# A change to a kernel

A Trainium2 kernel in Tile for eight cores. Each change is traced through the code before it is run; then its result is given, and at the end why.

## The inputs

From the reference program:

~~~python
D_MODEL = 2048
BATCH = 1
SEQ = 256
DEPTH = 1
CHUNK = 64
D_MIX = D_MODEL
HEAD_DIM = 128
LRU_HEADS = 6
D_LRU = LRU_HEADS * HEAD_DIM
CONV_A = 4
LRU_C = 8.0
CONV_GROUPS = 4
D_CONV = CONV_GROUPS * HEAD_DIM
CONV_B = 3
SB_HEADS = 6
D_SB = SB_HEADS * HEAD_DIM
Q_BLOCK = 128
IN_SPLIT_SIZES = (D_LRU, D_LRU, D_CONV, D_CONV, D_CONV, D_SB, D_SB, D_SB)
D_IN = 2 * D_LRU + 3 * D_CONV + 3 * D_SB
N_GROUPS = 4
EXPERTS_PER_GROUP = 8
N_EXPERTS = N_GROUPS * EXPERTS_PER_GROUP
TOP_K = 2
D_EXPERT = 512
ROW_BLOCK = 128
EPS = 1e-6
kernel_name = 'hymba_style_rglru_shortconv_stickbreak_hiermoe'
_drawn_inputs = setup_float32
def setup_float32(seed: int = 0) -> dict:
    key = jax.random.key(0)
    ks = jax.random.split(key, 24)
    f32 = jnp.float32
    nrm = lambda k, shape, sc: jax.random.normal(k, shape, f32) * sc
    u = jax.random.uniform(ks[9], (DEPTH, D_LRU), f32, minval=0.9, maxval=0.999)
    sig = u ** (1.0 / LRU_C)
    lam = jnp.log(sig) - jnp.log1p(-sig)
    return {
        'x': jax.random.normal(ks[0], (BATCH, SEQ, D_MODEL), f32),
        'norm_mix': 1.0 + nrm(ks[1], (DEPTH, D_MODEL), 0.1),
        'w_in': nrm(ks[2], (DEPTH, D_MODEL, D_IN), D_MODEL ** -0.5),
        'conv_a_w': nrm(ks[3], (DEPTH, CONV_A, D_LRU), CONV_A ** -0.5),
        'conv_a_b': nrm(ks[4], (DEPTH, D_LRU), 0.02),
        'lru_wa': nrm(ks[5], (DEPTH, LRU_HEADS, HEAD_DIM, HEAD_DIM), HEAD_DIM ** -0.5),
        'lru_ba': nrm(ks[6], (DEPTH, D_LRU), 0.02),
        'lru_wx': nrm(ks[7], (DEPTH, LRU_HEADS, HEAD_DIM, HEAD_DIM), HEAD_DIM ** -0.5),
        'lru_bx': nrm(ks[8], (DEPTH, D_LRU), 0.02),
        'lru_lam': lam,
        'conv_b_w': nrm(ks[10], (DEPTH, CONV_B, D_CONV), CONV_B ** -0.5),
        'q_norm': 1.0 + nrm(ks[11], (DEPTH, HEAD_DIM), 0.1),
        'k_norm': 1.0 + nrm(ks[12], (DEPTH, HEAD_DIM), 0.1),
        'mix_norm': 1.0 + nrm(ks[13], (DEPTH, D_MIX), 0.1),
        'w_out': nrm(ks[14], (DEPTH, D_MIX, D_MODEL), D_MIX ** -0.5),
        'norm_ffn': 1.0 + nrm(ks[15], (DEPTH, D_MODEL), 0.1),
        'w_router_group': nrm(ks[16], (DEPTH, D_MODEL, N_GROUPS), D_MODEL ** -0.5),
        'b_router_group': nrm(ks[17], (DEPTH, N_GROUPS), 0.01),
        'w_router_expert': nrm(ks[18], (DEPTH, D_MODEL, N_EXPERTS), D_MODEL ** -0.5),
        'b_router_expert': nrm(ks[19], (DEPTH, N_EXPERTS), 0.01),
        'w_gate': nrm(ks[20], (DEPTH, N_EXPERTS, D_MODEL, D_EXPERT), D_MODEL ** -0.5),
        'w_up': nrm(ks[21], (DEPTH, N_EXPERTS, D_MODEL, D_EXPERT), D_MODEL ** -0.5),
        'w_down': nrm(ks[22], (DEPTH, N_EXPERTS, D_EXPERT, D_MODEL), D_EXPERT ** -0.5),
    }
def setup_float32(seed=0):
    import zlib
    import numpy as np
    out = dict(_drawn_inputs(seed))
    spreads = {}
    factors = {'lru_ba': 8.0, 'lru_bx': 8.0, 'b_router_group': 8.0, 'b_router_expert': 4.225}
    for name, (base, spread) in spreads.items():
        noise = np.random.default_rng([zlib.crc32(name.encode()), seed]).standard_normal(out[name].shape)
        drawn = base * np.exp(spread * noise) if base else spread * noise
        out[name] = __import__('jax').numpy.asarray(drawn.astype(out[name].dtype))
    for name, factor in factors.items():
        out[name] = (out[name] * factor).astype(out[name].dtype)
    return out
def setup_inputs():
    return {k: jnp.asarray(v).astype(jnp.bfloat16) for k, v in setup_float32(0).items()}
~~~

## The kernel

This version passes the check below.

~~~python
import numpy as np
import concourse.bass as bass
from concourse import mybir
from concourse.libnrt import PhysicalAddress
from concourse.replica_groups import get_dma_mask_from_physical, logical_to_physical_core_id
BF = mybir.dt.bfloat16
F32 = mybir.dt.float32
F16 = mybir.dt.float16
ACT = mybir.ActivationFunctionType
OP = mybir.AluOpType
AX = mybir.AxisListType
EN = mybir.EngineType
GROUP = [list(range(8))]
D, T, C, CP = 2048, 256, 48, 64
EPS = 1e-6
NEG = -30000.0
def eight_engines(src, dst):
    mask = get_dma_mask_from_physical(src, dst)
    while mask.bit_count() > 8:
        mask &= mask - 1
    return mask
def input_shard_spec():
    eight = ("core_a", "core_b", "hbm")
    return {
        "w_gate": (None, eight, None, None),
        "w_up": (None, eight, None, None),
        "w_down": (None, eight, None, None),
        "w_out": (None, None, eight),
        "w_router_group": (None, eight, None),
        "w_router_expert": (None, eight, None),
    }
def kernel(tc, ins, outs):
    nc = tc.nc
    out = outs[0]
    V, S, P, G = nc.vector, nc.scalar, nc.tensor, nc.gpsimd
    def rows(ap, n):
        return ap.rearrange("(a b) -> a b", b=n)
    with tc.sbuf_pool(name="wp", bufs=9) as wp, tc.sbuf_pool(name="cp", bufs=1) as cp, tc.psum_pool(
        name="ps", bufs=4
    ) as ps:
        mxg = tc.sbuf_pool(name="mx", bufs=1)
        mx = tp = mxg.__enter__()
        def wslot(name):
            return wp.tile([128, 8192], BF, name=name, tag="w")
        def psa(shape, dt=F32, name="pa"):
            return ps.tile(shape, dt, name=name, tag="a")
        def psb(shape, dt=F32, name="pb"):
            return ps.tile(shape, dt, name=name, tag="b")
        order = tc.manual_schedule(engines={EN.PE, EN.Activation, EN.DVE, EN.Pool})
        order.__enter__()
        def within(v, hi):
            return nc.s_assert_within(v, 0, hi, skip_runtime_bounds_check_because="the core index is in range(8)")
        role, pids = {}, {}
        for eng, key in ((V, EN.DVE), (P, EN.PE), (G, EN.Pool), (S, EN.Activation)):
            pids[key] = eng.snap(eng.partition_id())
            role[key] = eng.snap(within(2 - pids[key] // 3, 2))
        tc.switch_hint(role, 3, "role")
        idb = cp.tile([128, 128], BF, name="idb")
        idh = cp.tile([128, 128], F16, name="idh")
        idf = cp.tile([128, 128], F32, name="idf")
        xh = wslot("xh")
        xt = xh[:, 0:4096].rearrange("p (t d) -> p t d", t=2)
        hT = xh[:, 4096:8192].bitcast(F16).rearrange("p (k t) -> p k t", k=16)
        for tt in range(2):
            for h in range(2):
                nc.sync.dma_start(out=xt[:, tt, h * 1024 : (h + 1) * 1024], in_=ins["x"][0, tt * 128 : (tt + 1) * 128, h * 1024 : (h + 1) * 1024])
        nm = cp.tile([16, 128], BF, name="nm")
        prm = cp.tile([26, 128], BF, name="prm")
        apid, gpid = pids[EN.Activation], pids[EN.Pool]
        spid = nc.sync.partition_id()
        sa, sb, so_ = spid // 3, spid // 6, (spid % 3) * 256
        offs = [
            so_ - sa * 3072 + sb * 4608 + 3072,
            so_ - sa * 3072 + sb * 4352 + 3840,
            so_ - sa * 1024 + 4608,
        ]
        offs = [within(o, 5376 - 256) for o in offs]
        winA, winB = wslot("winA"), wslot("winB")
        wv = [
            (winA if j < 2 else winB)[:, (j % 2) * 4096 : (j % 2 + 1) * 4096].rearrange("p (k c) -> p k c", k=16)
            for j in range(3)
        ]
        def win(j, h, eng, offs):
            eng.dma_start(
                out=wv[j][:, h * 8 : h * 8 + 8, :],
                in_=ins["w_in"][0, h * 1024 : h * 1024 + 1024, bass.ds(offs[j], 256)].rearrange("(k p) c -> p k c", p=128),
            )
        lw = mx.tile([128, 2, 2, 128], BF, name="lw")
        for j in range(2):
            win(j, 0, nc.sync, offs)
            win(j, 1, nc.sync, offs)
        wrb = mx.tile([128, 2, 36], BF, name="wrb")
        nc.sync.dma_start(out=wrb[:, :, 0:4], in_=ins["w_router_group"][0].rearrange("(p k) f -> p k f", p=128))
        nc.sync.dma_start(out=wrb[:, :, 4:36], in_=ins["w_router_expert"][0].rearrange("(p k) f -> p k f", p=128))
        nfo = mx.tile([128, 2], BF, name="nfo")
        nc.sync.dma_start(out=nfo[:], in_=ins["norm_ffn"][0, bass.ds(spid * 256, 256)].rearrange("(p k) -> p k", p=128))
        brw = cp.tile([1, 36], BF, name="brw")
        nc.sync.dma_start(out=brw[:, 0:4], in_=ins["b_router_group"][0:1, :])
        nc.sync.dma_start(out=brw[:, 4:36], in_=ins["b_router_expert"][0:1, :])
        prf = cp.tile([16, 128], BF, name="prf")
        nc.sync.dma_start(out=prf[:], in_=rows(ins["norm_ffn"][0, :], 128))
        wo = winB[:, 4096:8192].rearrange("p (c f) -> p c f", c=16)
        yg = mx.tile([128, 8, 512], F16, name="yg")
        w_out = ins["w_out"][0].rearrange("(c p) f -> p c f", p=128)
        for h in range(4):
            nc.sync.dma_start(out=wo[:, h * 4 : h * 4 + 4, :], in_=w_out[:, h * 4 : h * 4 + 4, :])
        stream = []
        def paced(o, i):
            ins_ = nc.sync.dma_start(out=o, in_=i)
            stream.append(ins_)
            if len(stream) > 4:
                tc.add_manual_dep(
                    ins_.ins,
                    stream[-5].ins.name,
                    mybir.DependencyInfo(mybir.DependencyClass.Sync, mybir.DependencyReason.DATA),
                    reason="pace",
                )
        first = {EN.SP: nc.sync.snap(within(1 - (spid + 7) // 8, 1))}
        gw, uw, dw = [], [], []
        for e in range(4):
            for lst, n in ((gw, "w_gate"), (uw, "w_up")):
                w = wslot(f"{n}{e}")
                wr = w[:].rearrange("p (k f) -> p k f", k=16)
                src = ins[n][0, e].rearrange("(k p) f -> p k f", p=128)
                for c in range(8):
                    paced(wr[:, c * 2 : c * 2 + 2, :], src[:, c * 2 : c * 2 + 2, :])
                lst.append(wr)
        for n in range(4):
            w = wslot(f"w_down{n}")
            wr = w[:].rearrange("p (e k f) -> p e k f", e=4, k=4)
            nh = 2 if n == 3 else 1
            for h in range(nh):
                w_ = 512 // nh
                for e in range(4):
                    src = ins["w_down"][0, e, :, n * 512 + h * w_ : n * 512 + (h + 1) * w_].rearrange("(k p) f -> p k f", p=128)
                    for c in range(2 // nh):
                        k0, k1 = c * 2 * nh, (c + 1) * 2 * nh
                        paced(wr[:, e, k0:k1, h * w_ : (h + 1) * w_], src[:, k0:k1, :])
            dw.append(wr)
        tc.switch_hint(first, 2, "store")
        onesb = cp.tile([128, 128], BF, name="onesb")
        nones = cp.tile([128, 128], BF, name="nones")
        epsT = cp.tile([128, 1], F32, name="epsT")
        tiny = cp.tile([128, 1], F32, name="tiny")
        tri = cp.tile([128, 128], BF, name="tri")
        negU = cp.tile([128, 128], BF, name="negU")
        nmT = cp.tile([128, 16], F32, name="nmT")
        ss = cp.tile([128, 2, 2], F32, name="ss")
        rst = cp.tile([128, 2], F32, name="rst")
        xres = mx.tile([128, 2, 256], BF, name="xres")
        xs = yg[:].rearrange("p a b -> p (a b)").rearrange("p (t d) -> p t d", t=2)
        def begin():
            nc.scalar.dma_start(out=nm[:], in_=rows(ins["norm_mix"][0, :], 128))
            S.preload_act_table_set("natural_log_exp_and_others")
            ao_ = (apid % 3) * 256
            nc.scalar.dma_start(out=prm[0:8, :], in_=ins["conv_a_w"][0, :, bass.ds(ao_, 256)].rearrange("k (h c) -> k h c", h=2))
            nc.scalar.dma_start(out=prm[8:10, :], in_=rows(ins["conv_a_b"][0, bass.ds(ao_, 256)], 128))
            G.memset(idh[:], 0.0)
            G.affine_select(out=idh[:], in_=idh[:], pattern=[[-1, 128]], compare_op=OP.not_equal, fill=1.0, base=0, channel_multiplier=1)
            ga_, gb_, go_ = gpid // 3, gpid // 6, (gpid % 3) * 256
            for i, n in enumerate(["lru_lam", "lru_ba", "lru_bx"]):
                nc.gpsimd.dma_start(out=prm[10 + 2 * i : 12 + 2 * i, :], in_=rows(ins[n][0, bass.ds(go_, 256)], 128))
            nc.gpsimd.dma_start(out=prm[16:22, :], in_=ins["conv_b_w"][0, :, bass.ds((gpid // 7) * 256, 256)].rearrange("k (h c) -> k h c", h=2))
            nc.gpsimd.dma_start(out=prm[22:23, :], in_=ins["q_norm"][0:1, :])
            nc.gpsimd.dma_start(out=prm[23:24, :], in_=ins["k_norm"][0:1, :])
            nc.gpsimd.dma_start(out=prm[24:26, :], in_=rows(ins["mix_norm"][0, bass.ds(within(go_ - ga_ * 1280 + gb_ * 2048 + 1280, 2048 - 256), 256)], 128))
            V.memset(onesb[:], 1.0)
            V.memset(nones[:], -1.0)
            V.memset(epsT[:], EPS)
            V.memset(tiny[:], 1e-19)
            V.tensor_copy(idb[:], idh[:])
            V.tensor_copy(idf[:], idh[:])
            G.affine_select(out=tri[:], in_=onesb[:], pattern=[[1, 128]], compare_op=OP.is_gt, fill=0.0, base=0, channel_multiplier=-1)
            G.affine_select(out=negU[:], in_=nones[:], pattern=[[-1, 128]], compare_op=OP.is_ge, fill=0.0, base=0, channel_multiplier=1)
            npT = psa([128, 16], BF, name="nmT_ps")
            P.transpose(npT[:], nm[:], idb[0:16, 0:16])
            V.tensor_copy(nmT[:], npT[:])
            for tt in range(2):
                for h in range(2):
                    S.activation(out=xs[:, tt, h * 1024 : (h + 1) * 1024], in_=xt[:, tt, h * 1024 : (h + 1) * 1024], func=ACT.Square, accum_out=ss[:, tt, h : h + 1])
                V.tensor_tensor(out=ss[:, tt, 0:1], in0=ss[:, tt, 0:1], in1=ss[:, tt, 1:2], op=OP.add)
                S.activation(out=rst[:, tt : tt + 1], in_=ss[:, tt, 0:1], func=ACT.Ln, scale=1.0 / D, bias=epsT[:])
                S.activation(out=rst[:, tt : tt + 1], in_=rst[:, tt : tt + 1], func=ACT.Exp, scale=-0.5)
                V.tensor_scalar(out=xs[:, tt, :], in0=xt[:, tt, :], scalar1=rst[:, tt : tt + 1], scalar2=None, op0=OP.mult)
            for q in range(8):
                tt, kq = q // 4, q % 4
                pt = (psa if q % 2 else psb)([128, 4, 128], F16, name="xT_ps")
                for kk in range(4):
                    P.transpose(pt[:, kk, :], xs[:, tt, (kq * 4 + kk) * 128 : (kq * 4 + kk + 1) * 128], idh[:])
                if q % 4 in (0, 1):
                    V.tensor_tensor(out=hT[:, kq * 4 : kq * 4 + 4, tt * 128 : (tt + 1) * 128], in0=pt[:], in1=nmT[:, kq * 4 : kq * 4 + 4].unsqueeze(2).to_broadcast([128, 4, 128]), op=OP.mult)
                else:
                    for kk in range(4):
                        S.activation(out=hT[:, kq * 4 + kk, tt * 128 : (tt + 1) * 128], in_=pt[:, kk, :], func=ACT.Copy, scale=nmT[:, kq * 4 + kk : kq * 4 + kk + 1])
        yn = mx.tile([128, 2 * T], F16, name="yn")
        def proj_ch(j, h):
            p_ = psb([128, T], name="proj_ps")
            for k in range(16):
                P.matmul(p_[:], lhsT=wv[j][:, k, h * 128 : (h + 1) * 128], rhs=hT[:, k, :], start=(k == 0), stop=(k == 15))
            return p_
        def proj_tok(p_, j, half):
            for tt in range(2):
                for k in range(half * 8, half * 8 + 8):
                    P.matmul(p_[:, tt, :], lhsT=hT[:, k, tt * 128 : (tt + 1) * 128], rhs=wv[j][:, k, :], start=(half == 0 and tt == 0 and k == 0), stop=(half == 1 and tt == 1 and k == 15), skip_group_check=True)
        def ptrans(pool):
            pT = psa([128, 26], BF, name="prmT_ps")
            P.transpose(pT[:], prm[:], idb[0:26, 0:26])
            pr_ = pool.tile([128, 26], F32, name="pr")
            V.tensor_copy(pr_[:], pT[:])
            return pr_
        def ynorm(pool, pr_, src, lny=None):
            ysq = pool.tile([128, 2, T], BF, name="ysq")
            lny = lny or pool.tile([128, 2, T], F32, name="lny")
            yss = [psa([128, T], name="yss_ps") for _ in range(2)]
            for s in range(2):
                S.activation(out=ysq[:, s, :], in_=src[s], func=ACT.Square)
                P.matmul(yss[s][:], lhsT=onesb[:], rhs=ysq[:, s, :], start=True, stop=True)
            for s in range(2):
                S.activation(out=lny[:, s, :], in_=yss[s][:], func=ACT.Ln, scale=1.0 / 128, bias=epsT[:])
                S.activation(out=lny[:, s, :], in_=lny[:, s, :], func=ACT.Exp, scale=-0.5)
                V.scalar_tensor_tensor(out=yn[:, s * T : (s + 1) * T], in0=src[s], scalar=pr_[:, 24 + s : 25 + s], in1=lny[:, s, :], op0=OP.mult, op1=OP.mult)
        begin()
        for arm in tc.Switch(role, 3, "role"):
            with tc.sbuf_pool(name=f"arm{arm}", bufs=1) as ap_:
                def t_(name, dt=F32, shape=(128, 2, T)):
                    return ap_.tile(list(shape), dt, name=name)
                if arm != 1:
                    po = within((gpid % 3) * 256 - (gpid // 3) * 1024 + 4608, 5376 - 256)
                    for h in range(2):
                        win(2, h, nc.gpsimd, {2: po})
                else:
                    hs = gpid % 3
                    for i, n in enumerate(["lru_wa", "lru_wx"]):
                        nc.gpsimd.dma_start(out=lw[:, i, :, :], in_=ins[n][0, bass.ds(within(hs * 2, 4), 2), :, :].rearrange("a i j -> i a j"))
                if arm == 2:
                    q_ps, k_ps, v_ps = (psb([128, 2, T], name="proj_ps") for _ in range(3))
                    ngm = t_("ngm", BF, (128, 128))
                    V.tensor_scalar(out=ngm[:], in0=tri[:], scalar1=-1.0, scalar2=-NEG, op0=OP.add, op1=OP.mult)
                    proj_tok(q_ps, 0, 0)
                    proj_tok(q_ps, 0, 1)
                    for tt in range(2):
                        for k in range(16):
                            P.matmul(k_ps[:, tt, :], lhsT=hT[:, k, tt * 128 : (tt + 1) * 128], rhs=wv[1][:, k, :], start=(tt == 0 and k == 0), stop=(tt == 1 and k == 15), skip_group_check=True)
                    def norm(nme, src, t0, t1):
                        n = t1 - t0
                        v4 = src[:, t0:t1, :].rearrange("p t (h c) -> p (t h) c", h=2)
                        sq = t_(f"{nme}sq{t0}", F32, (128, 2 * n, 128))
                        nr = t_(f"{nme}nr{t0}", F32, (128, n, 2))
                        nf = nr[:].rearrange("p t h -> p (t h)")
                        S.activation(out=sq[:], in_=v4, func=ACT.Square)
                        V.tensor_reduce(out=nf, in_=sq[:], axis=AX.X, op=OP.add)
                        S.activation(out=nr[:], in_=nr[:], func=ACT.Ln, scale=1.0 / 128, bias=epsT[:])
                        S.activation(out=nr[:], in_=nr[:], func=ACT.Exp, scale=-0.5)
                        sc = t_(f"{nme}sc{t0}", F16, (128, 2 * n, 128))
                        if n == 2:
                            V.tensor_tensor(out=sc[:], in0=v4, in1=nf.unsqueeze(2).to_broadcast([128, 4, 128]), op=OP.mult)
                        else:
                            V.tensor_scalar(out=sc[:, 0, :], in0=v4[:, 0, :], scalar1=nf[:, 0:1], scalar2=None, op0=OP.mult)
                            S.activation(out=sc[:, 1, :], in_=v4[:, 1, :], func=ACT.Copy, scale=nf[:, 1:2])
                        return sc
                    def flip(dst, sc, t0):
                        for t in range(sc.shape[1] // 2):
                            for h in range(2):
                                P.transpose(dst[:, h, (t0 + t) * 128 : (t0 + t + 1) * 128], sc[:, t * 2 + h, :], idh[:])
                    qn, kn = t_("qT", F16), t_("kT", F16)
                    qs = norm("q", q_ps, 0, 2)
                    k0 = norm("k", k_ps, 0, 1)
                    pr = ptrans(ap_)
                    gqk = t_("gqk", F32, (128, 1))
                    V.scalar_tensor_tensor(out=gqk[:], in0=pr[:, 22:23], scalar=float(128.0**-0.5), in1=pr[:, 23:24], op0=OP.mult, op1=OP.mult)
                    tq, tk = psa([128, 2, T], F16, name="qT_ps"), psa([128, 2, T], F16, name="kT_ps")
                    flip(tq, qs, 0)
                    V.tensor_scalar(out=qn[:], in0=tq[:], scalar1=gqk[:], scalar2=None, op0=OP.mult)
                    flip(tk, k0, 0)
                    k1 = norm("k", k_ps, 1, 2)
                    proj_tok(v_ps, 2, 0)
                    flip(tk, k1, 1)
                    S.activation(out=kn[:, 0, :], in_=tk[:, 0, :], func=ACT.Copy)
                    V.tensor_copy(kn[:, 1, :], tk[:, 1, :])
                    mm = lambda o, l, r, st=False, sp=False: P.matmul(o, lhsT=l, rhs=r, start=st, stop=sp, skip_group_check=True)
                    Zs, az, L, W = [], [], [], []
                    for h in range(2):
                        Z = psa([128, 384], name="Z_ps")
                        mm(Z[:, 0:128], idb[:], ngm[:], st=True)
                        mm(Z[:, 256:384], idb[:], ngm[:])
                        mm(Z[:, 0:256], kn[:, h, 0:128], qn[:, h, :])
                        mm(Z[:, 256:384], kn[:, h, 128:256], qn[:, h, 128:256])
                        Zs.append(Z)
                        az.append(t_(f"az{h}", F32, (128, 384)))
                        L.append(t_(f"L{h}", F16, (128, 384)))
                        W.append(t_(f"W{h}", F16, (128, 384)))
                    S.activation(out=az[0][:], in_=Zs[0][:], func=ACT.Abs)
                    S.activation(out=az[1][:], in_=Zs[1][:], func=ACT.Abs)
                    proj_tok(v_ps, 2, 1)
                    for h in range(2):
                        S.activation(out=az[h][:], in_=az[h][:], func=ACT.Exp, scale=-1.0)
                        S.activation(out=az[h][:], in_=az[h][:], func=ACT.Ln, bias=1.0)
                        V.scalar_tensor_tensor(out=L[h][:], in0=Zs[h][:], scalar=0.0, in1=az[h][:], op0=OP.max, op1=OP.add)
                    vt = t_("vt", F16)
                    V.tensor_copy(vt[:], v_ps[:])
                    for h in range(2):
                        Z = Zs[h]
                        mm(Z[:, 0:256], negU[:], L[h][:, 0:256])
                        mm(Z[:, 128:256], nones[:], L[h][:, 256:384])
                        mm(Z[:, 256:384], negU[:], L[h][:, 256:384], sp=True)
                        S.activation(out=W[h][:], in_=Z[:], func=ACT.Exp)
                    ysrc = []
                    for h in range(2):
                        yc = psb([128, T], name="yc_ps")
                        mm(yc[:], vt[:, 0, h * 128 : (h + 1) * 128], W[h][:, 0:256], st=True)
                        mm(yc[:, 128:256], vt[:, 1, h * 128 : (h + 1) * 128], W[h][:, 256:384], sp=True)
                        ysrc.append(yc[:])
                    ynorm(ap_, pr, ysrc)
                elif arm == 1:
                    xpad = t_("xpad", F16, (128, 2, 4 + T))
                    V.memset(xpad[:, :, 0:4], 0.0)
                    xa_ps = [proj_ch(0, h) for h in range(2)]
                    pr = ptrans(ap_)
                    col = lambda i: pr[:, i : i + 1]
                    spl, spn, sp8 = t_("spl", F32, (128, 2)), t_("spn", F32, (128, 2)), t_("sp8", F32, (128, 2, 2))
                    lam = pr[:, 10:12]
                    S.activation(out=spl[:], in_=lam, func=ACT.Abs)
                    S.activation(out=spl[:], in_=spl[:], func=ACT.Exp, scale=-1.0)
                    S.activation(out=spl[:], in_=spl[:], func=ACT.Ln, bias=1.0)
                    S.preload_act_table_set("sigmoid_and_others")
                    dg = t_("dg", BF, (128, 4, 2, 128))
                    for k in range(4):
                        for h in range(2):
                            V.tensor_scalar(out=dg[:, k, h, :], in0=idb[:], scalar1=col(2 * k + h), scalar2=None, op0=OP.mult)
                    V.tensor_scalar(out=spn[:], in0=lam, scalar1=-1.0, scalar2=0.0, op0=OP.mult, op1=OP.max)
                    V.tensor_tensor(out=spl[:], in0=spl[:], in1=spn[:], op=OP.add)
                    V.tensor_scalar(out=sp8[:, 0, :], in0=spl[:], scalar1=8.0, scalar2=None, op0=OP.mult)
                    V.tensor_scalar(out=sp8[:, 1, :], in0=spl[:], scalar1=-8.0, scalar2=None, op0=OP.mult)
                    ga_ps = [proj_ch(1, 0)]
                    for h in range(2):
                        V.tensor_copy(xpad[:, h, 4:], xa_ps[h][:])
                    xac, xab = t_("xac"), t_("xab", F16)
                    g2, tg = t_("g2"), t_("tg")
                    r_, i_, th = t_("r_"), t_("i_"), t_("th")
                    cps = []
                    for h in range(2):
                        cps.append(psa([128, T], name="conv_ps"))
                        for k in range(4):
                            P.matmul(cps[h][:], lhsT=dg[:, k, h, :], rhs=xpad[:, h, 1 + k : 1 + k + T], start=(k == 0), stop=(k == 3))
                        S.activation(out=xab[:, h, :], in_=cps[h][:], func=ACT.Identity, bias=col(8 + h))
                    gps = []
                    for h in range(2):
                        gp = psa([128, 2, T], name="gate_ps")
                        for i in range(2):
                            P.matmul(gp[:, i, :], lhsT=lw[:, i, h, :], rhs=xab[:, h, :], start=True, stop=True)
                        gps.append(gp)
                        S.activation(out=r_[:, h, :], in_=gp[:, 0, :], func=ACT.Sigmoid, bias=col(12 + h))
                        S.activation(out=th[:, h, :], in_=r_[:, h, :], func=ACT.Tanh, scale=sp8[:, 0, h : h + 1])
                    ga_ps.append(proj_ch(1, 1))
                    for h in range(2):
                        V.tensor_scalar(out=xac[:, h, :], in0=cps[h][:], scalar1=col(8 + h), scalar2=None, op0=OP.add)
                        S.activation(out=i_[:, h, :], in_=gps[h][:, 1, :], func=ACT.Sigmoid, bias=col(14 + h))
                    for h in range(2):
                        S.activation(out=g2[:, h, :], in_=ga_ps[h][:], func=ACT.Square)
                        V.scalar_tensor_tensor(out=g2[:, h, :], in0=g2[:, h, :], scalar=1.0 / 0.044715, in1=ga_ps[h][:], op0=OP.add, op1=OP.mult)
                    for h in range(2):
                        S.activation(out=tg[:, h, :], in_=g2[:, h, :], func=ACT.Tanh, scale=0.7978845608028654 * 0.044715)
                    S.preload_act_table_set("natural_log_exp_and_others")
                    a_, l1, l2, hh = r_, t_("l1"), th, g2
                    for h in range(2):
                        G.tensor_tensor(out=i_[:, h, :], in0=i_[:, h, :], in1=xac[:, h, :], op=OP.mult)
                        V.scalar_tensor_tensor(out=tg[:, h, :], in0=tg[:, h, :], scalar=1.0, in1=ga_ps[h][:], op0=OP.add, op1=OP.mult)
                    for h in range(2):
                        S.activation(out=l1[:, h, :], in_=th[:, h, :], func=ACT.Ln, scale=2.0, bias=tiny[:])
                        S.activation(out=l2[:, h, :], in_=th[:, h, :], func=ACT.Ln, bias=1.0)
                        V.tensor_tensor(out=l1[:, h, :], in0=l1[:, h, :], in1=l2[:, h, :], op=OP.subtract)
                    for h in range(2):
                        S.activation(out=a_[:, h, :], in_=r_[:, h, :], func=ACT.Exp, scale=sp8[:, 1, h : h + 1])
                        S.activation(out=l1[:, h, :], in_=l1[:, h, :], func=ACT.Exp, scale=0.5)
                        V.tensor_tensor(out=l1[:, h, :], in0=l1[:, h, :], in1=i_[:, h, :], op=OP.mult)
                        V.tensor_tensor_scan(out=hh[:, h, :], data0=a_[:, h, :], data1=l1[:, h, :], initial=0.0, op0=OP.mult, op1=OP.add)
                        V.scalar_tensor_tensor(out=hh[:, h, :], in0=tg[:, h, :], scalar=0.5, in1=hh[:, h, :], op0=OP.mult, op1=OP.mult)
                    ynorm(ap_, pr, [hh[:, 0, :], hh[:, 1, :]], l1)
                else:
                    cg, cpad, ca = t_("cg"), t_("cpad", F32, (128, 2, 2 + T)), t_("ca")
                    V.memset(cpad[:, :, 0:2], 0.0)
                    b_ps = [proj_ch(0, h) for h in range(2)]
                    pr = ptrans(ap_)
                    c_ps = [psa([128, T], name="proj_c") for h in range(2)]
                    for h in range(2):
                        for k in range(16):
                            P.matmul(c_ps[h][:], lhsT=wv[1][:, k, h * 128 : (h + 1) * 128], rhs=hT[:, k, :], start=(k == 0), stop=(k == 15))
                        S.activation(out=cg[:, h, :], in_=c_ps[h][:], func=ACT.Copy)
                    x_ps = [proj_ch(2, h) for h in range(2)]
                    for s in range(2):
                        V.tensor_tensor(out=cpad[:, s, 2:], in0=x_ps[s][:], in1=cg[:, s, :], op=OP.mult)
                        S.activation(out=ca[:, s, :], in_=cpad[:, s, 0:T], func=ACT.Copy, scale=pr[:, 16 + s : 17 + s])
                        for k in range(1, 3):
                            V.scalar_tensor_tensor(out=ca[:, s, :], in0=cpad[:, s, k : k + T], scalar=pr[:, 16 + 2 * k + s : 17 + 2 * k + s], in1=ca[:, s, :], op0=OP.mult, op1=OP.add)
                        V.tensor_tensor(out=ca[:, s, :], in0=ca[:, s, :], in1=b_ps[s][:], op=OP.mult)
                    ynorm(ap_, pr, [ca[:, 0, :], ca[:, 1, :]], cg)
        def exchange(o, i, **pat):
            with tc.collective(replica_groups=GROUP, shared_outs=[o], sems=1) as cc:
                (rv,) = cc.sems
                inc = cc.remote_dma_broadcast_einops(o, i, remote_sem=rv, **pat)
                cc.wait_inc(rv, inc, acquire=[o])
        vpid = nc.vector.partition_id()
        id8 = cp.tile([128, 128], BF, name="id8")
        V.tensor_scalar(out=id8[:], in0=idf[:], scalar1=0.125, scalar2=None, op0=OP.mult)
        sel = cp.tile([128, 16], BF, name="sel")
        with nc.allow_low_precision(reason="0/1 values"):
            V.tensor_reduce(out=sel[:], in_=idf[:].rearrange("p (r a) -> p a r", a=16), axis=AX.X, op=OP.add)
        iot = cp.tile([128, C], F32, name="iot")
        G.iota(iot[:], pattern=[[1, C]], base=0, channel_multiplier=0, allow_small_or_imprecise_dtypes=True)
        Sw = cp.tile([128, 2, 4, CP], BF, name="Sw")
        G.memset(Sw[:], 0.0)
        vpid = pids[EN.DVE]
        V.tensor_copy(xres[:], xt[:, :, bass.ds(vpid * 256, 256)])
        wr = mx.tile([128, 2, 36], F32, name="wr")
        V.tensor_tensor(out=wr[:], in0=wrb[:], in1=nfo[:].unsqueeze(2).to_broadcast([128, 2, 36]), op=OP.mult)
        hid = []
        for e in range(4):
            h = cp.tile([128, 4, CP], BF, name=f"hid{e}")
            G.memset(h[:], 0.0)
            hid.append(h)
        exchange(yg[:], yn[:], repeat="R p f -> S p R f")
        x2f = mx.tile([128, 2, 256], F32, name="x2f")
        x2m = cp.tile([128, 2, 256], BF, name="x2m")
        lgm = cp.tile([128, 2, 37], F32, name="lgm")
        xT2p = psa([128, 4, 128], name="x2T_ps")
        j2 = mx.tile([128, T], F32, name="j2")
        for tt in range(2):
            px = psb([128, 256], name="x2_ps")
            for c in range(16):
                r, s = c // 2, c % 2
                ct = 10 + c if r < 3 else 2 * (r - 3) + s
                P.matmul(px[:], lhsT=yg[:, r, s * T + tt * 128 : s * T + (tt + 1) * 128], rhs=wo[:, ct, :], start=(c == 0), stop=(c == 15))
            V.tensor_tensor(out=x2f[:, tt, :], in0=px[:], in1=xres[:, tt, :], op=OP.add)
            S.activation(out=x2m[:, tt, :], in_=x2f[:, tt, :], func=ACT.Copy)
        for tt in range(2):
            for kk in range(2):
                P.transpose(xT2p[:, tt * 2 + kk, :], x2f[:, tt, :].rearrange("p (c k) -> p k c", k=2)[:, kk, :], idf[:])
            S.activation(out=j2[:], in_=x2f[:, tt, :], func=ACT.Square, accum_out=lgm[:, tt, 36:37])
        x2T = mx.tile([128, 4, 128], F32, name="x2T")
        V.tensor_copy(x2T[:], xT2p[:])
        lp = psa([128, 2, 36], name="lg_ps")
        for tt in range(2):
            for kk in range(2):
                P.matmul(lp[:, tt, :], lhsT=x2T[:, tt * 2 + kk, :], rhs=wr[:, kk, :], start=(kk == 0), stop=(kk == 1))
        V.tensor_copy(lgm[:, :, 0:36], lp[:])
        npF = psa([128, 16], BF, name="nfT_ps")
        P.transpose(npF[:], prf[:], idb[0:16, 0:16])
        nfT = cp.tile([128, 16], F32, name="nfT")
        V.tensor_copy(nfT[:], npF[:])
        bps = psa([128, 36], name="br_ps")
        P.matmul(bps[:], lhsT=onesb[0:1, :], rhs=brw[:], start=True, stop=True)
        brt = cp.tile([128, 36], F32, name="brt")
        V.tensor_copy(brt[:], bps[:])
        x2g = cp.tile([128, 8, 512], BF, name="x2g")
        lgg = cp.tile([128, 8, 74], F32, name="lgg")
        with tc.collective(replica_groups=GROUP, shared_outs=[x2g[:], lgg[:]], sems=2) as cc:
            s0, s1 = cc.sems
            i0 = cc.remote_dma_broadcast_einops(x2g[:], x2m[:].rearrange("p a b -> p (a b)"), remote_sem=s0, repeat="R p f -> S p R f")
            i1 = cc.remote_dma_broadcast_einops(lgg[:], lgm[:].rearrange("p a b -> p (a b)"), remote_sem=s1, repeat="R p f -> S p R f")
            cc.wait_inc(s0, i0, acquire=[x2g[:]])
            cc.wait_inc(s1, i1, acquire=[lgg[:]])
        x2v = x2g[:].rearrange("p r (t f) -> p t r f", t=2)
        lg = cp.tile([128, 2, 37], F32, name="lg")
        V.tensor_reduce(out=lg[:].rearrange("p a b -> p (a b)"), in_=lgg[:].rearrange("p r f -> p f r"), axis=AX.X, op=OP.add)
        rs2 = cp.tile([128, 2], F32, name="rs2")
        S.activation(out=rs2[:], in_=lg[:, :, 36], func=ACT.Ln, scale=1.0 / D, bias=epsT[:])
        S.activation(out=rs2[:], in_=rs2[:], func=ACT.Exp, scale=-0.5)
        lo = cp.tile([128, 2, 36], F32, name="lo")
        for tt in range(2):
            V.scalar_tensor_tensor(out=lo[:, tt, :], in0=lg[:, tt, 0:36], scalar=rs2[:, tt : tt + 1], in1=brt[:], op0=OP.mult, op1=OP.add)
        gm = cp.tile([128, 2], F32, name="gm")
        V.tensor_reduce(out=gm[:], in_=lo[:, :, 0:4], axis=AX.X, op=OP.max)
        gs = cp.tile([128, 2, 4], F32, name="gs")
        V.tensor_tensor(out=gs[:], in0=lo[:, :, 0:4], in1=gm[:].unsqueeze(2).to_broadcast([128, 2, 4]), op=OP.subtract)
        gk = cp.tile([128, 2, 4], F32, name="gk")
        V.tensor_scalar(out=gk[:], in0=gs[:], scalar1=0.0, scalar2=-1.0, op0=OP.is_ge, op1=OP.add)
        S.activation(out=gs[:], in_=gs[:], func=ACT.Exp)
        den = cp.tile([128, 2], F32, name="den")
        V.tensor_reduce(out=den[:], in_=gs[:], axis=AX.X, op=OP.add)
        le = cp.tile([128, 2, 32], F32, name="le")
        for tt in range(2):
            V.scalar_tensor_tensor(
                out=le[:, tt, :].rearrange("p (g e) -> p g e", g=4),
                in0=gk[:, tt, :].unsqueeze(2).to_broadcast([128, 4, 8]),
                scalar=1e30,
                in1=lo[:, tt, 4:36].rearrange("p (g e) -> p g e", g=4),
                op0=OP.mult,
                op1=OP.add,
            )
        m8 = cp.tile([128, 2, 8], F32, name="m8")
        for tt in range(2):
            V.max(out=m8[:, tt, :], in_=le[:, tt, :])
        st = cp.tile([128, 2, 32], F32, name="st")
        V.tensor_tensor(out=st[:], in0=le[:], in1=m8[:, :, 1:2].to_broadcast([128, 2, 32]), op=OP.is_ge)
        V.tensor_tensor(out=le[:], in0=le[:], in1=m8[:, :, 0:1].to_broadcast([128, 2, 32]), op=OP.subtract)
        S.activation(out=le[:], in_=le[:], func=ACT.Exp)
        V.tensor_tensor(out=le[:], in0=le[:], in1=st[:], op=OP.mult)
        e2 = cp.tile([128, 2], F32, name="e2")
        V.tensor_reduce(out=e2[:], in_=le[:], axis=AX.X, op=OP.add)
        V.tensor_tensor(out=e2[:], in0=e2[:], in1=den[:], op=OP.mult)
        V.reciprocal(e2[:], e2[:])
        so = cp.tile([128, 2, 4], F32, name="so")
        V.tensor_copy(so[:], st[:, :, bass.ds(vpid * 4, 4)])
        sob = cp.tile([128, 2, 4], BF, name="sob")
        V.tensor_copy(sob[:], so[:])
        go = cp.tile([128, 2, 4], F32, name="go")
        V.tensor_tensor(out=go[:], in0=le[:, :, bass.ds(vpid * 4, 4)], in1=e2[:].unsqueeze(2).to_broadcast([128, 2, 4]), op=OP.mult)
        pp = psa([128, 2, 4], name="pos_ps")
        P.matmul(pp[:, 0, :], lhsT=tri[:], rhs=sob[:, 0, :], start=True, stop=True)
        P.matmul(pp[:, 1, :], lhsT=tri[:], rhs=sob[:, 1, :], start=True, stop=False)
        P.matmul(pp[:, 1, :], lhsT=onesb[:], rhs=sob[:, 0, :], start=False, stop=True)
        pos = cp.tile([128, 2, 4], F32, name="pos")
        V.scalar_tensor_tensor(out=pos[:], in0=so[:], scalar=-1000.0, in1=pp[:], op0=OP.mult, op1=OP.add)
        V.tensor_scalar(out=pos[:], in0=pos[:], scalar1=1000.0, scalar2=None, op0=OP.add)
        Dg = cp.tile([128, 2, 4, C], BF, name="Dg")
        Sg = cp.tile([128, 2, 4 * C], BF, name="Sg")
        V.tensor_tensor(out=Dg[:].rearrange("p t e c -> p (t e) c"), in0=iot[:].unsqueeze(1).to_broadcast([128, 8, C]), in1=pos[:].rearrange("p t e -> p (t e)").unsqueeze(2).to_broadcast([128, 8, C]), op=OP.subtract)
        for tt in range(2):
            V.tensor_scalar(out=Sg[:, tt, :], in0=Dg[:, tt, :, :].rearrange("p e c -> p (e c)"), scalar1=0.0, scalar2=rs2[:, tt : tt + 1], op0=OP.is_equal, op1=OP.mult)
        mxg.__exit__(None, None, None)
        lateg = tc.sbuf_pool(name="late", bufs=2, reuse_waits="tile")
        lp_ = tp = lateg.__enter__()
        xe = lp_.tile([128, 16, 4 * C], BF, name="xe", bufs=1)
        for k2 in range(8):
            gx = (psa if k2 % 2 else psb)([128, 2, 4 * C], name="gx_ps")
            for kk in range(2):
                k = k2 * 2 + kk
                for tt in range(2):
                    P.matmul(
                        gx[:, kk, :],
                        lhsT=x2g[:, k // 2, tt * 256 + (k % 2) * 128 : tt * 256 + (k % 2) * 128 + 128],
                        rhs=Sg[:, tt, :],
                        start=(tt == 0),
                        stop=(tt == 1),
                    )
            if k2 % 2:
                V.tensor_tensor(out=xe[:, k2 * 2 : k2 * 2 + 2, :], in0=gx[:], in1=nfT[:, k2 * 2 : k2 * 2 + 2].unsqueeze(2).to_broadcast([128, 2, 4 * C]), op=OP.mult)
            else:
                for kk in range(2):
                    S.activation(out=xe[:, k2 * 2 + kk, :], in_=gx[:, kk, :], func=ACT.Copy, scale=nfT[:, k2 * 2 + kk : k2 * 2 + kk + 1])
        S.preload_act_table_set("silu_and_others")
        for e in range(4):
            h = hid[e]
            gu = psb([128, 8, C], name="gu_ps")
            for half, wt in ((0, gw[e]), (1, uw[e])):
                for k in range(16):
                    for m in range(4):
                        P.matmul(
                            gu[:, half * 4 + m, :],
                            lhsT=wt[:, k, m * 128 : (m + 1) * 128],
                            rhs=xe[:, k, e * C : (e + 1) * C],
                            start=(half == 0 and k == 0 and m == 0),
                            stop=(half == 1 and k == 15),
                            skip_group_check=True,
                        )
            sg = tp.tile([128, 4, C], F32, name="sg", tag="sg")
            S.activation(out=sg[:], in_=gu[:, 0:4, :], func=ACT.Silu)
            V.tensor_tensor(out=h[:, :, 0:C], in0=sg[:], in1=gu[:, 4:8, :], op=OP.mult)
            if e == 1:
                V.scalar_tensor_tensor(out=Sw[:, :, :, 0:C], in0=Dg[:], scalar=0.0, in1=go[:].unsqueeze(3).to_broadcast([128, 2, 4, C]), op0=OP.is_equal, op1=OP.mult)
            if e == 2:
                pw = psa([128, 4, 128], BF, name="pw_ps")
                for pair in range(2):
                    for tt in range(2):
                        P.transpose(pw[:, pair * 2 + tt, :], Sw[:, tt, pair * 2 : pair * 2 + 2, :].rearrange("p e c -> p (e c)"), idb[:])
                Pw = cp.tile([128, 4, 128], BF, name="Pw")
                V.tensor_copy(Pw[:], pw[:])
        chunks = [(0, 0, 512), (1, 0, 512), (2, 0, 512), (3, 0, 256), (3, 256, 256)]
        last = len(chunks) - 1
        def down(i, pair):
            n, c0, w = chunks[i]
            yr = tp.tile([128, w], BF, name=f"yr{pair}", tag=f"yr{pair}")
            od = psb([128, w], name="od_ps")
            for j in range(2):
                e = pair * 2 + j
                for hk in range(4):
                    P.matmul(od[64 * j : 64 * j + 64, :], lhsT=hid[e][:, hk, :], rhs=dw[n][:, e, hk, c0 : c0 + w], start=(hk == 0), stop=(hk == 3), skip_group_check=True)
            if pair == 0 or i == last:
                V.tensor_copy(yr[:], od[:])
            else:
                S.copy(yr[:], od[:])
            return yr
        def combine(i, pcs, pair, yr, stop):
            for tt in range(2):
                P.matmul(pcs[tt][:], lhsT=Pw[:, pair * 2 + tt, :], rhs=yr[:], start=False, stop=stop)
        def residual(i):
            n, c0, w = chunks[i]
            pcs = [psa([128, w], name="pc_ps") for _ in range(2)]
            for tt in range(2):
                r0 = n * 2 + c0 // 256
                P.matmul(pcs[tt][:], lhsT=id8[:], rhs=x2v[:, tt, r0 : r0 + w // 256, :], start=True, stop=False)
            return pcs
        pieces = [(0, 512), (512, 1024), (1536, 256), (1792, 256)]
        where = [(0, 0), (1, 0), (1, 512), (2, 0), (3, 0)]
        parts = [lp_.tile([128, 2, w], BF, name=f"part{x}", bufs=1) for x, (_, w) in enumerate(pieces)]
        def leave(i, pcs):
            x, c = where[i]
            V.tensor_copy(parts[x][:, 0, c : c + chunks[i][2]], pcs[0][:])
            S.copy(parts[x][:, 1, c : c + chunks[i][2]], pcs[1][:])
        def produce(i):
            y0 = down(i, 0)
            pcs = residual(i)
            y1 = down(i, 1)
            combine(i, pcs, 0, y0, False)
            combine(i, pcs, 1, y1, True)
            leave(i, pcs)
        def total(x):
            w = pieces[x][1]
            if x == 1:
                fin = xe[0:16].rearrange("p a b -> p (a b)")[:, 0 : 2 * w].rearrange("p (t f) -> p t f", t=2)
            else:
                fin = tp.tile([16, 2, w], BF, name=f"fin{x}", bufs=1)[:]
            for c in range(0, w, 512):
                for tt in range(2):
                    n = min(512, w - c)
                    pf = psa([16, n], name="pf_ps")
                    P.matmul(pf[:], lhsT=sel[:], rhs=rcvs[x][:, tt, c : c + n], start=True, stop=True)
                    if tt == 0:
                        V.tensor_copy(fin[:, tt, c : c + n], pf[:])
                    else:
                        S.copy(fin[:, tt, c : c + n], pf[:])
            return fin
        rcvs = [lp_.tile([128, 2, w], BF, name=f"rcv{x}", bufs=1) for x, (_, w) in enumerate(pieces)]
        obs = [lp_.tile([128, 2, w], BF, name=f"ob{x}", bufs=1) for x, (_, w) in enumerate(pieces)]
        with tc.collective(replica_groups=GROUP, shared_outs=[t[:] for t in rcvs + obs], sems=3 * len(pieces)) as cc:
            sems = cc.sems
            def scatter(x, after=None):
                inc = cc.remote_dma_broadcast_einops(rcvs[x][:], parts[x][:], remote_sem=sems[2 * x], rearrange="R (S a) t f -> S (R a) t f")
                if after is not None:
                    tc.add_manual_dep(
                        cc.last_trigger.ins,
                        after.ins.name,
                        mybir.DependencyInfo(mybir.DependencyClass.Sync, mybir.DependencyReason.DATA),
                        reason="behind the weights",
                    )
                cc.wait_inc(sems[2 * x], inc, acquire=[rcvs[x][:]])
            def gather(x):
                fin = total(x)
                for arm in tc.SwitchCoreId([EN.Pool], n=128):
                    r = arm.logical % 8
                    to = PhysicalAddress.from_phys(logical_to_physical_core_id(arm.logical - r))
                    mask = eight_engines(arm.pa.phys, to.phys)
                    sent = sems[2 * len(pieces) + x]
                    cc.remote_dma(
                        obs[x][r * 16 : r * 16 + 16],
                        fin,
                        remote_sem=sems[2 * x + 1],
                        pid=to.pnc,
                        routing_id=to.rid,
                        dma_engine_mask=mask,
                        local_sem=sent,
                    )
                    cc.wait_inc(sent, mask.bit_count(), acquire_for_writing=[fin], block_collective=x == len(pieces) - 1)
                    if r == 0:
                        cc.wait_inc(sems[2 * x + 1], 8 * mask.bit_count(), acquire=[obs[x][:]])
            def store(x):
                c, w = pieces[x]
                nc.sync.dma_start(out=out[0, :, c : c + w].rearrange("(t p) f -> p t f", p=128), in_=obs[x][:])
            late = stream[-4]
            produce(0)
            scatter(0)
            produce(1)
            gather(0)
            produce(2)
            scatter(1, late)
            produce(3)
            scatter(2, late)
            y0 = down(last, 0)
            pcs = residual(last)
            combine(last, pcs, 0, y0, False)
            y1 = down(last, 1)
            combine(last, pcs, 1, y1, True)
            leave(last, pcs)
            scatter(3, late)
            gather(1)
            gather(2)
            gather(3)
            for arm in tc.Switch(first, 2, "store"):
                if arm == 1:
                    for x in range(len(pieces)):
                        store(x)
        lateg.__exit__(None, None, None)
        order.__exit__(None, None, None)
~~~

## The check

Each version is built for the chip and then run in the instruction-level simulator with its race detector on. The run must end, and the outputs must be finite and agree with the reference within bounds. A version can fail by a data race, a semaphore race, a deadlock, NaN or inf, wrong values, a read of memory that it has not written, or a refusal by the build. The simulator fills memory that was never written with NaN and refuses most reads of bytes that still belong to an earlier tile. Tile gives a tile its slot at its first write; tiles of one tag take their slots in the order in which the code first writes them, while other ready work may be reordered; a deadlock over slots is found when the kernel is built.

## Change 1, to the kernel above

~~~diff
--- before.py
+++ after.py
@@ -590,8 +590,8 @@
                 r0 = n * 2 + c0 // 256
                 P.matmul(pcs[tt][:], lhsT=id8[:], rhs=x2v[:, tt, r0 : r0 + w // 256, :], start=True, stop=False)
             return pcs
-        pieces = [(0, 512), (512, 1024), (1536, 256), (1792, 256)]
-        where = [(0, 0), (1, 0), (1, 512), (2, 0), (3, 0)]
+        pieces = [(0, 512), (512, 512), (1024, 512), (1536, 256), (1792, 256)]
+        where = [(i, 0) for i in range(5)]
         parts = [lp_.tile([128, 2, w], BF, name=f"part{x}", bufs=1) for x, (_, w) in enumerate(pieces)]
         def leave(i, pcs):
             x, c = where[i]
@@ -660,24 +660,27 @@
             produce(0)
             scatter(0)
             produce(1)
+            scatter(1)
             gather(0)
+            store(0)
             produce(2)
-            scatter(1, late)
+            scatter(2, late)
+            gather(1)
+            store(1)
             produce(3)
-            scatter(2, late)
+            scatter(3, late)
             y0 = down(last, 0)
             pcs = residual(last)
             combine(last, pcs, 0, y0, False)
             y1 = down(last, 1)
             combine(last, pcs, 1, y1, True)
             leave(last, pcs)
-            scatter(3, late)
-            gather(1)
-            gather(2)
-            gather(3)
+            scatter(4, late)
+            for x in range(2, 5):
+                gather(x)
             for arm in tc.Switch(first, 2, "store"):
                 if arm == 1:
-                    for x in range(len(pieces)):
+                    for x in range(2, 5):
                         store(x)
         lateg.__exit__(None, None, None)
         order.__exit__(None, None, None)
~~~

### Trace

1. The diff, hunk by hunk.
   - Hunk 1: `pieces` goes from four to five entries: columns 0, 512, 1024 (512 wide each), then 1536 and 1792 (256 wide each). `where` becomes `(i, 0)`. The tiles `part{x}`, `rcv{x}`, `ob{x}` and `fin{x}` and the count `sems=3 * len(pieces)` follow.
   - Hunk 2: `scatter(1)` moves before `gather(0)` and has no `late`. `store(0)` and `store(1)` appear as plain calls. `gather(1)` moves before `produce(3)`. The scatters of pieces 2, 3 and 4 carry `late`. The final Switch stores only x = 2, 3, 4.

2. Indices of `leave`. For i = 0, `where[0] = (0, 0)` and chunk width 512 fills `parts[0]`, which is [128, 2, 512]. For i = 2, (2, 0) with width 512 fills `parts[2]`. For i = 4, (4, 0) with width 256 fills `parts[4]`. The output columns are 0–512, 512–1024, 1024–1536, 1536–1792 and 1792–2048, each matching its chunk. Coverage is complete.

3. Semaphores. There are now 15. Scatter x uses `sems[2 * x]`: 0, 2, 4, 6, 8. The gather's remote semaphore is `sems[2 * x + 1]`: 1, 3, 5, 7, 9. The local one is `sems[2 * len(pieces) + x]`: 10 to 14. All indices are distinct and below 15, so no wait shares a counter with another piece. `block_collective` is true for x = 4 only, and `gather(4)` is still the last gather.

4. `total(x)` with the new widths. For x = 1, `fin` takes `[:, 0 : 2 * w]` = 1024 elements of the 3072 per partition in `xe`, viewed as [16, 2, 512]. Could this overwrite `xe` while it is still wanted? Its last readers are the gate/up matmuls of expert 3, and `hid[3]` comes from their result before any `down(i, 1)`. Those are written before `gather(1)`, and Tile tracks the write after read on `xe`. The `for c` loop runs once per piece, so `pf` is at most [16, 512] float32, which is one bank.

5. Space. Old `fin` tiles took 2048 + 1024 + 1024 bytes. The new ones (x = 0, 2, 3, 4) take 2048 + 2048 + 1024 + 1024 = 6144, a growth of 2048. `part`, `rcv` and `ob` stay at 8192 each.
   - Pool `late`: `xe` 6144, `sg` 2 × 768 = 1536, `yr0` and `yr1` 2 × 2 × 1024 = 4096, 24576 for the three groups, `fin` 6144. Sum 42496.
   - Pool `wp`: 9 × 16384 = 147456.
   - Pool `cp`: up to `negU` 2896; `nmT`, `ss`, `rst`, `id8`, `sel`, `iot` bring 3464; `Sw` 1024, `hid` 2048, `x2m` 1024, `lgm` 296, `nfT` 64, `brt` 144 bring 8064; `x2g` 8192 and `lgg` 2368 bring 18624; `lg` through `pos` 1368 bring 19992; `Dg`, `Sg`, `Pw` bring 22552. Rounding each tile to 32 bytes adds 296, giving 22848.
   - Total 147456 + 22848 + 42496 = 212800. The Trainium skill's SBUF page gives 224 − 16 = about 208 KiB. This just fits on that account. It is tight, but it is not an overflow.

6. Order on the engines and possible deadlock. PE now runs the `pf` matmuls of piece 1 after `produce(2)`. They need `rcvs[1]` from every core, sent by `scatter(1)`, which precedes `gather(0)` on each core and depends only on `produce(1)`. `scatter(2, late)` stands before `gather(1)` and its trigger waits for a weight DMA `stream[-4]`. That DMA needs a `wp` slot. The tag has 9 slots and 15 tiles, so the `w_down` tiles take slots of `w_gate`/`w_up` tiles released by the expert loop, which is already past. No cycle appears. Tag `a` has 4 banks and each `pf` is released by one copy.

7. SP queue. `store(0)` is written after all paced weight loads. If it waits for `gather(0)`, nothing that `gather(0)` needs is issued later on SP.

8. Who runs `store(0)`? The definition is `nc.sync.dma_start(out=out[0, :, c : c + w]..., in_=obs[x][:])`, with no condition inside. In the version before, every call stood under `for arm in tc.Switch(first, 2, "store")` and `if arm == 1`. The selector is `1 - (spid + 7) // 8`: spid 0 gives 1 − 0 = 1, spid 1 gives 1 − 1 = 0, spid 7 gives 1 − 14 // 8 = 0. So only core 0 stored. Now `store(0)` and `store(1)` run on all eight cores.

9. Are the bytes of `obs[0]` written on cores 1 to 7? Its only writer is the `cc.remote_dma` in `gather`, sent to `to`, computed from `arm.logical - r` with `r = arm.logical % 8`. For logical 0 the destination is core 0, for logical 5 it is 5 − 5 = core 0, for logical 7 it is core 0. Each sends 16 partitions, `r * 16 : r * 16 + 16`, so core 0 receives all 128 and cores 1 to 7 receive none. No local instruction writes any `ob{x}` tile.

10. Does a wait cover the other cores? The arrival wait is `if r == 0: cc.wait_inc(sems[2 * x + 1], 8 * mask.bit_count(), acquire=[obs[x][:]])`. Core 3 never acquires `obs[0]`. Its `store(0)` reads 128 × 2 × 512 bf16 values from a slot that nobody filled on that core. The `late` pool sits where `mx` and the arm pools were, so those bytes are either an old tile's (for instance part of `yg`) or never written. Either is a forbidden read. On core 0 the same DMA is sound.

11. The destination. Whether `out` is one DRAM tensor shared by the cores or one per core is not printed. If it is shared, cores 1 to 7 also write columns 0–1023 unordered with core 0's correct rows. That would be a second consequence of the same lines, and the read in step 10 comes before the write.

12. Weighing. Re-indexing, semaphores, space and order close. The unconditional `store(0)` reads `obs[0]` on seven cores where it is never written, on every schedule. `store(1)` repeats it. The forecast is a refused read of unwritten or foreign bytes, ahead of NaN in the output or a race on `out`.

Verdict before the run: it reads memory that it has not written, or goes out of bounds (chance of passing: 5 in 100).

### Result

The version read memory that it had not written, or went out of bounds.

~~~text
concourse.bass_interp.WorkerFailure: Worker process crashed during simulation: 2 (exit code 1), 3 (exit code 1), 4 (exit code 1), 5 (exit code 1), 6 (exit code 1), 7 (exit code 1), 8 (exit code 1)
Worker 2 raised RuntimeError: Attempt to read data for sbuf tensor ob0_1718 (id: 137) accessed memory that's potentially conflicting with
- ksq1_865 (line 226, id: 74)
- knr1_866 (line 226, id: 75)
- ksc1_871 (line 226, 
~~~

## Trying a fix

Steps 8 to 10 name this fault. The workers listed are 2 to 8, likely cores 1 to 7, and worker 2's conflict is on `ob0`, the source of `store(0)`, with arm 2's old `ksq1`, `knr1` and `ksc1`. The message is cut there. `store(1)` has the same slip.

~~~diff
--- before.py
+++ after.py
@@ -663,9 +663,12 @@
             scatter(1)
             gather(0)
-            store(0)
             produce(2)
             scatter(2, late)
             gather(1)
-            store(1)
+            for arm in tc.Switch(first, 2, "store"):
+                if arm == 1:
+                    for x in range(2):
+                        store(x)
+            tc.switch_hint(first, 2, "rest")
             produce(3)
             scatter(3, late)
@@ -679,5 +682,5 @@
             for x in range(2, 5):
                 gather(x)
-            for arm in tc.Switch(first, 2, "store"):
+            for arm in tc.Switch(first, 2, "rest"):
                 if arm == 1:
                     for x in range(2, 5):
~~~

Only core 0, where all 128 partitions of each `ob` tile arrive, now reads them, and both early stores stay ahead of `produce(3)`. No tile or semaphore is added. The new risk is a second Switch on SP with its own hint inside the collective, which the build may refuse; a fault in the five-piece order may also have been hidden. A pass is likelier than not. Chance of passing: 72 in 100.

The patched version passed the check.

The run confirms that with both early stores under `if arm == 1` the check passes, and `ob0` is read only where it is filled; the patched version was not run on a chip. It cures the fault and keeps the five pieces. It gives up the place of `store(0)`, now written after `gather(1)`, behind `produce(2)`. Whether the separate `"rest"` hint was needed was not tested alone.

## Why change 1 failed

The rule that decides the case is that a slot's bytes still belong to its earlier tile until the new tile is written on that core; the checker enforces it, and the message shows it. A count is not a writer: the `wait_inc` under `r == 0` is padded in the other arms at the join, yet it brings no data. On a chip the bare stores would move stale bytes; whether that harms depends on whether `out` is shared, which is not printed.

The trace in hindsight. Steps 8 to 10 decided it: selector, destination, missing writer. Step 6, "the `w_down` tiles take slots of `w_gate`/`w_up` tiles", is likely false for the first: of 15 tiles on 9 slots, `xh`, `winA` and `winB` free three, taken by `w_gate3`, `w_up3` and `w_down0`; only the other three take gate/up slots. The no-cycle conclusion stands.

Step 10, "Core 3 never acquires `obs[0]`", omits the join: a later dependent there waits for the padded count too. Its "part of `yg`" was a guess; the tiles that the message shows are an arm's.

Step 11 rests on lines that are not printed. The patched version leaves it open, since only core 0 stores there.

To carry over. When a store is moved out of a core-selecting Switch, check on each core which instruction or remote send fills its source tile, not only whether a count is awaited.
